# A change to a kernel

A Trainium2 kernel in raw Bass. Each change is traced through the code before it is run; then its result is given, and at the end why.

## The inputs

From the reference program:

~~~python
D_MODEL = 2048
BATCH = 1
SEQ = 256
DEPTH = 1
SB_HEADS = 8
SB_HEAD_DIM = 128
SB_WIDTH = SB_HEADS * SB_HEAD_DIM
Q_BLOCK = 128
S5_WIDTH = 1024
S5_GROUP = 16
S5_GROUPS = S5_WIDTH // S5_GROUP
S5_STATE = 64
ML_HEADS = 4
ML_HEAD_DIM = 256
ML_WIDTH = ML_HEADS * ML_HEAD_DIM
ML_CHUNK = 64
ML_CONV = 4
N_GROUPS = 4
EXPERTS_PER_GROUP = 8
N_EXPERTS = N_GROUPS * EXPERTS_PER_GROUP
TOP_K = 2
EXPERT_FF = 256
EPS = 1e-6
IN_SIZES = (SB_WIDTH, SB_WIDTH, SB_WIDTH,
            S5_WIDTH,
            ML_WIDTH, ML_WIDTH, ML_WIDTH, ML_WIDTH,
            ML_HEADS, ML_HEADS,
            D_MODEL, D_MODEL, D_MODEL)
IN_COLS = sum(IN_SIZES)
HEAD_DIM = 128
BRANCH_WIDTH = D_MODEL // 2
N_BRANCH = 3
PLE_DIM = 256
NORM_EPS = 1e-6
LRU_BLOCK = 64
LRU_BLOCKS = BRANCH_WIDTH // LRU_BLOCK
CONV_WIDTH = 4
LRU_C = 8.0
NSA_HEADS = BRANCH_WIDTH // HEAD_DIM
NSA_KV_HEADS = 2
NSA_GROUP = NSA_HEADS // NSA_KV_HEADS
NSA_KV_WIDTH = NSA_KV_HEADS * HEAD_DIM
CMP_BLOCK = 32
def setup_inputs(seed=0):
    out = dict(first_inputs(seed))
    for name, value in second_inputs(seed + 1).items():
        if name != "x":
            out[name + "_2"] = value
    return out
def setup_inputs(seed=0):
    import zlib
    import numpy as np
    out = dict(_drawn_inputs(seed))
    spreads = {}
    factors = {'norm_mix_g': 8.0,
     'norm_moe_g': 5.444,
     'final_g': 3.04,
     'b_ada': 2.825,
     'ml_conv': 4.292,
     'ml_i_bias': 47.757,
     'ml_f_bias': 3.688,
     's5_lam_re': 64.0,
     's5_lam_im': 63.056,
     's5_log_dt': 64.0,
     's5_b_re': 64.0,
     's5_b_im': 64.0,
     's5_c_re': 64.0,
     's5_c_im': 64.0,
     's5_w_glu': 6.478,
     'moe_b_group': 8.0,
     'moe_b_router': 6.919,
     'ln_gain_2': 3.398,
     'conv_b_2': 2.718,
     'lru_ba_2': 42.013,
     'lru_bx_2': 32.702,
     'cmp_pos_2': 8.0,
     'nsa_q_gain_2': 8.0,
     'nsa_k_gain_2': 8.0,
     'fox_q_gain_2': 8.0,
     'fox_k_gain_2': 8.0,
     'ple_gain_2': 8.0}
    for name, (base, spread) in spreads.items():
        noise = np.random.default_rng([zlib.crc32(name.encode()), seed]).standard_normal(out[name].shape)
        drawn = base * np.exp(spread * noise) if base else spread * noise
        out[name] = jnp.asarray(drawn.astype(out[name].dtype))
    for name, factor in factors.items():
        out[name] = (out[name] * factor).astype(out[name].dtype)
    return out
~~~

## The kernel

This version passes the check below. Parts that the changes do not touch are left out, as marked.

~~~python
import concourse.bass as bass
from concourse import mybir
F32 = mybir.dt.float32
F32R = mybir.dt.float32r
ALU = mybir.AluOpType
ACT = mybir.ActivationFunctionType
AX = mybir.AxisListType.X
ds = bass.ds
P = 128
T = 256
D = 2048
DT = D // P
W = 1024
WT = W // P
CH = 16 * P
# ... lines 16 to 19 left out
SB_SCALE = 128 ** -0.5
ML_SCALE = 256 ** -0.5
N_EXP, N_GRP, PER_GRP = 32, 4, 8
CAP = 32
N_OVER = 15
TEAM = 4
TILES = N_EXP + N_OVER
GROUP = 2 * TEAM
TILE_GROUPS = (TILES + GROUP - 1) // GROUP
PICK_AT = 27
# ... lines 30 to 37 stand in the diff
          ("fox", 32), ("p_c", 8), ("g_c", 16), ("wout2", 16), ("ple", 2), ("pgate", 16)]
BASE, NMAIN = {}, 0
for _name, _n in PHASES:
    BASE[_name] = NMAIN
    NMAIN += _n
NADA = 32
def expert_stream():
    for p, team in enumerate(TEAMS):
        yield from ((tile, c) for c in range(4) for tile in team)
# ... lines 47 to 54 stand in the diff
    return RING_ORDER[i % RING]
B2 = {"kv": 0, "bf": 12, "nsa": 13, "g_a": 45, "g_b": 61, "fox": 77, "g_c": 109}
NB2 = 125
VECS = [("b_ada", 96), ("g_mix", 16), ("g_moe", 16), ("g_fin", 16), ("g_ln2", 16), ("g_ple", 16), ("b2", NB2),
        ("conv2", 8 * 4), ("conv2b", 8), ("lru_ba", 8), ("lru_bx", 8), ("lru_lam", 8), ("conv", 4 * 16),
        ("s5_d", 8), ("b_if", 1), ("b_rt", 1), ("nsa_q", 1), ("nsa_k", 1), ("fox_q", 1), ("fox_k", 1),
        ("quarter", 1), ("one", 1), ("c", 16), ("lam_re", 32), ("lam_im", 32), ("log_dt", 32)]
VC, NV = {}, 0
for _name, _n in VECS:
    VC[_name] = NV
# ... lines 65 to 67 left out
def build(nc, dr):
    B0 = 16512
    top = [B0]
    def sb(name, shape, dt=F32, at=None):
        size = 4
        for s in shape[1:]:
            size *= s
        size = (size + 31) // 32 * 32
        if at is None:
            at = top[0]
            top[0] += size
        return nc.alloc_sbuf_tensor_at(name, shape, dt, offset=at)
    stage = sb("stage", [P, 4, CH])
# ... lines 81 to 87 stand in the diff
    xl = sb("xl", [P, DT, T], F32R)
    ident = sb("ident", [P, P])
    ones = sb("ones", [P, P])
    vec = sb("vec", [P, NV])
    mod = sb("mod", [P, 96])
    a1 = sb("a1", [P, 16])
    a2 = sb("a2", [P, 16])
    cact = sb("cact", [P, 16])
    vtmp = sb("vtmp", [P, 56])
    rinv = sb("rinv", [P, T])
    foxf = sb("foxf", [P, T])
    rms_red = sb("rms_red", [P, T])
    D0 = top[0]
# ... lines 101 to 103 left out
    class Area:
        def __init__(self, at, end):
            self.at, self.end = at, end
        def __call__(self, name, shape, dt=F32):
# ... lines 108 to 110 left out
            b = sb(name, shape, dt, at=self.at)
            self.at += (size + 31) // 32 * 32
            assert self.at <= self.end, (name, self.at, self.end)
            return b
    yh = sb("yh", [P, WT, T], F32R, at=D0)
    yl = sb("yl", [P, WT, T], F32R, at=D0 + 8192)
    yh2 = sb("yh2", [P, WT, T], F32R, at=D0 + 16384)
    yl2 = sb("yl2", [P, WT, T], F32R, at=D0 + 24576)
    dh = sb("dh", [P, DT, T], F32R, at=D0)
    dl = sb("dl", [P, DT, T], F32R, at=D0 + 16384)
    sq = sb("sq", [P, DT, T], at=D0)
    ada_row = sb("ada_row", [P, 2, 512], at=D0)
    sq1 = sb("sq1", [P, DT, T], at=M0)
    hb = sb("hb", [P, DT, T], at=D0 + 16384)
    merged = sb("merged", [P, DT, T], at=M0)
    ptmp1 = sb("ptmp1", [P, DT, T], at=D0 + 16384)
    ptmp2 = sb("ptmp2", [P, DT, T], at=S0)
    ar = Area(D0 + 16384, M0)
    A = {}
    for n, s in [("q", [P, T]), ("k", [P, T]), ("v", [P, T]), ("u", [P, T]), ("soft", [P, 2, T]),
                 ("zm", [P, 2, T]), ("sp", [P, 2, T]), ("w", [P, 2, T]), ("vtok", [P, 2, P]), ("du", [P, T]),
# ... lines 132 to 156 left out
    side_at = [S0 + 14336, S0 + 14336, S0 + 12288, XH0]
    side_buf = [sb(f"side_buf{u}", [P, CH], at=at) for u, at in enumerate(side_at)]
    side_row = [sb(f"side_row{u}", [P, 512], at=at) for u, at in enumerate(side_at)]
    ar = Area(S0, END)
    R = {}
    for n, s in [("lg", [64, T]), ("L", [P, 2, 64]), ("gmax", [P, 2]), ("eg", [P, 2, 4]), ("gsum", [P, 2]),
# ... lines 163 to 166 left out
                 ("pick", [P, 2, 4, 8]), ("cnt", [P, 32]), ("over", [P, 32]), ("first", [P, 32]), ("incl", [P, 32]),
                 ("slot", [P, 2, 32]), ("far", [P, 2, 32]), ("is1", [P, 2, 32]), ("s1", [P, 2]), ("s2", [P, 2]),
                 ("gw", [P, 2, 2]), ("off", [P, 2, 2, len(TEAMS)]), ("iota", [P, T]), ("ltri", [P, P]), ("erow", [P, 32]),
                 ("gofs", [P, len(TEAMS)]), ("xe", [P, N_OVER, 32]), ("xf", [P, N_OVER, 32]), ("eid", [P, N_OVER]),
                 ("pk", [P, 2, T])]:
        R[n] = ar("R_" + n, s)
    slots = ar("R_slots", [P, 2, 2], mybir.dt.int32)
    eidx = ar("R_eidx", [P, N_OVER], mybir.dt.int32)
    live = ar("R_live", [P, N_OVER], mybir.dt.int32)
    assert ar.at <= END
    xt_hi = sb("xt_hi", [P, 2, D], F32R, at=D0)
    xt_lo = sb("xt_lo", [P, 2, D], F32R, at=M0)
    ar = Area(D0 + 16384, M0)
    X = {}
    for n, s, dt in [("ysb", [P, D], F32), ("s", [P, T], F32), ("hid", [P, T], F32), ("hT", [P, 2, P], F32),
# ... lines 182 to 188 stand in the diff
    C = {}
    for n, s, dt in [("kvraw", [P, 12, T], F32), ("kvsq", [P, 4, T], F32), ("xr", [P, 32, 32], F32),
                     ("xrh", [P, 32, 32], F32R), ("xrl", [P, 32, 32], F32R), ("hidc", [P, 4, 32], F32), ("cw2", [P, 4, P], F32),
                     ("pos", [P, 2, 32], F32), ("bf", [P, T], F32)]:
        C[n] = ar("C_" + n, s, dt)
    for i, at in enumerate((S0, S0 + 4096)):
        C[("vrh", "vrl")[i]] = sb("C_" + ("vrh", "vrl")[i], [P, 32, 32], F32R, at=at)
    hid_rows = sb("hid_rows", [32, 2, T], at=S0 + 16384)
    ar = Area(M0, S0)
    for n, s in [("ks", [P, 4, T]), ("vtok", [P, 4, 2, P]), ("q", [P, T]), ("qn", [P, T]), ("ng", [P, 2, T]), ("lg", [P, 2, T]),
# ... lines 199 to 220 left out
    acc = nc.alloc_psum_tensor("acc", [P, 4, 512], F32)
# ... lines 222 to 239 left out
    lo_ready = nc.alloc_semaphore("lo_ready")
    chunk_done = nc.alloc_semaphore("chunk_done")
# ... lines 242 to 306 left out
    ot_used = nc.alloc_semaphore("ot_used")
    xt_done = nc.alloc_semaphore("xt_done")
    xt_h = nc.alloc_semaphore("xt_h")
    xt_l = nc.alloc_semaphore("xt_l")
    pos_done = nc.alloc_semaphore("pos_done")
    pick_ready = nc.alloc_semaphore("pick_ready")
    xg_done = nc.alloc_semaphore("xg_done")
    xg_ready = nc.alloc_semaphore("xg_ready")
    s_ready = nc.alloc_semaphore("s_ready")
    hid_ready = nc.alloc_semaphore("hid_ready")
# ... lines 317 to 322 stand in the diff
    yg_in = nc.alloc_semaphore("yg_in")
    dg_ready = nc.alloc_semaphore("dg_ready")
    comb_done = nc.alloc_semaphore("comb_done")
    slots_ready = nc.alloc_semaphore("slots_ready")
    moe_ev = nc.alloc_semaphore("moe_ev")
    lgt_done = nc.alloc_semaphore("lgt_done")
    rt_d = nc.alloc_semaphore("rt_d")
    rt_a = nc.alloc_semaphore("rt_a")
    hid_t = nc.alloc_semaphore("hid_t")
    c0_d = nc.alloc_semaphore("c0_d")
# ... lines 333 to 345 left out
    vo_m = nc.alloc_semaphore("vo_m")
    vo_ch = nc.alloc_semaphore("vo_ch")
    vb_ch = nc.alloc_semaphore("vb_ch")
    vb_conv = nc.alloc_semaphore("vb_conv")
    vo_s = nc.alloc_semaphore("vo_s")
    vo_h = nc.alloc_semaphore("vo_h")
    vo_l = nc.alloc_semaphore("vo_l")
    load = [nc.alloc_semaphore(f"load{k}") for k in range(4)]
    ADA_TURNS = NADA // 4
    C0_D = 29
# ... lines 356 to 361 stand in the diff
    def _(sp):
        for k in range(4):
            sp.dma_start(stage[:, k, :], dr["ada"][k]).then_inc(load[k], 16)
        with sp.Fori(1, ADA_TURNS) as i:
            for k in range(4):
                sp.wait_ge(ada_used, i * 4 + (k - 3))
                sp.dma_start(stage[:, k, :], dr["ada"][i * 4 + k]).then_inc(load[k], 16)
        for k in range(4):
            sp.wait_ge(ada_used, NADA - 3 + k)
            sp.dma_start(stage[:, k, :], dr["main"][k]).then_inc(load[k], 16)
        def put(k, n):
            sp.wait_ge(hi_ready, n - 3)
            sp.wait_ge(lo_ready, n - 3)
            sp.dma_start(stage[:, k, :], dr["main"][n]).then_inc(load[k], 16)
        kv0 = BASE["kv"]
        with sp.Fori(1, kv0 // 4) as i:
            for k in range(4):
# ... lines 379 to 385 stand in the diff
                sp.wait_ge(expert_used, i - RING + 1)
            elif i < 4:
# ... lines 388 to 405 stand in the diff
            if n < kv0 + 4:
                sp.wait_ge(expert_used, last_in[n % 4] + 1)
            put(n % 4, n)
        with sp.Fori(full // 4, NMAIN // 4) as i:
            for k in range(4):
                put(k, i * 4 + k)
        for n in range(NMAIN // 4 * 4, NMAIN):
            put(n % 4, n)
        for g in range(4):
            sp.wait_ge(ot_used, 16 + 16 + 16 + 4 * g + 4)
            sp.dma_start(dr["out"][:, 4 * g:4 * g + 4, :], x[:, 4 * g:4 * g + 4, :]).then_inc(x_in, 16)
        sp.wait_ge(x_in, 16 * 5)
    def each(eng, base, n, step, i0=0):
# ... lines 419 to 423 left out
        elif full:
# ... lines 425 to 427 left out
            step(*slot(base + j), j)
    def heads(eng, body):
        body(0, None)
        with eng.Fori(1, 8) as i:
            body(i, i - 1)
        body(None, 7)
    @block.gpsimd
    def _(pool):
        def low(k, q, t=None):
            n = q * 4 + k
# ... lines 438 to 448 stand in the diff
            pool.dma_start(y_rows[team[0] * CAP:team[0] * CAP + rows, :], X["ysb"][0:rows, :]).then_inc(y_out, 16)
        pool.wait_ge(y_out, 16 * len(TEAMS))
        for w in range(2):
            for h in range(2):
                pool.indirect_dma_start(yg[:, w, h, :], None, y_rows[:, :],
                                        bass.IndirectOffsetOnAxis(ap=slots[:, w, h:h + 1], axis=0)).then_inc(yg_in, 16)
        each(pool, BASE["kv"], NMAIN - BASE["kv"], low)
    @block.tensor
    def _(pe):
        def mm(o, w, r, start=True, stop=True):
            return pe.matmul(o, w, r, start=start, stop=stop)
        def chunk(k, q, cols, kts, ah, al, mid=None, split=None):
# ... lines 461 to 464 left out
            for c in range(cols):
                o = acc[:, k, c * T:(c + 1) * T]
                for t in range(kts):
                    if split is not None and t % 4 == 0:
                        pe.wait_ge(rms_lo, split + t // 4 + 1)
                    w = w_hi[:, k, (c * kts + t) * P:(c * kts + t + 1) * P]
# ... lines 471 to 474 left out
                if c == 0:
                    pe.wait_ge(lo_ready, n + 1)
                for t in range(kts):
                    last = mm(o, w_lo[:, k % 2, (c * kts + t) * P:(c * kts + t + 1) * P], ah[:, t, :],
                              False, t == kts - 1)
            last.then_inc(chunk_done, 1)
        def wide(k, q, t=None, mid=None, split=None):
            chunk(k, q, 1, DT, xh, xl, mid, split)
# ... lines 483 to 491 left out
        def deep(k, q, t=None):
            chunk(k, q, 1, DT, dh, dl)
# ... lines 494 to 496 left out
        def ada_part(src, t, bank):
            for j in range(4):
                rs = slice(32 * j, 32 * j + 32)
                last = mm(wk[rs, bank, :], cact[:, t:t + 1].to_broadcast([P, 32]), src[:, j * 512:(j + 1) * 512], t == 0, t == DT - 1)
# ... lines 501 to 510 left out
        for i in range(NADA):
            v, t = i // DT, i % DT
            pe.wait_ge(load[i % 4], 16 * (i // 4) + 16)
            ada_part(stage[:, i % 4, :], t, 2 + v).then_inc(ada_used, 1)
            if i == 8:
                pe.wait_ge(vec_in, 16 * 2)
                pe.wait_ge(rms_sq, 1)
                for d in range(DT):
                    last = mm(wk[:, 0, 0:T], ones[:], sq1[:, d, :], d == 0, d == DT - 1)
# ... lines 520 to 529 left out
        def stage_a(g, s):
            def bu(j):
# ... lines 532 to 536 left out
                rs = slice(32 * j, 32 * j + 32)
                mm(wk[:, 2, 0:T], A["bcur"][rs, 0, :], A["u"][rs, :])
                mm(wk[:, 2, T:2 * T], A["bcur"][rs, 1, :], A["u"][rs, :]).then_inc(bu_done, 1)
            def cmm(j):
                rs = slice(32 * j, 32 * j + 32)
# ... lines 542 to 558 left out
            def sums():
                pe.wait_ge(spm_ready, s + 1)
                mm(wk[:, 1, 0:T], A["tri"][:], A["sp"][:, 0, :], True, False)
                mm(wk[:, 1, 0:T], ones[:], A["sp"][:, 1, :], False, True)
                mm(wk[:, 1, T:2 * T], A["tri"][:], A["sp"][:, 1, :]).then_inc(cum_done, 1)
# ... lines 564 to 654 left out
        for i in range(8):
# ... lines 656 to 659 left out
            for j in range(4):
                last = pe.transpose(acc[:, i % 4, j * P:(j + 1) * P], hb[:, 4 * q4 + j, h * P:(h + 1) * P], ident[:])
# ... lines 662 to 671 left out
        def gather(g):
            pe.wait_ge(pick_ready, g + 1)
            for i in range(8):
                n = g * 8 + i
                bank = 2 + i % 2
                if n >= 2:
                    pe.wait_ge(xg_ready, n - 1)
                for j in range(2):
                    t = 2 * i + j
                    o = acc[:, bank, j * T:(j + 1) * T]
                    for h in range(2):
# ... lines 683 to 715 stand in the diff
            if p:
                pe.wait_ge(hT_ready, p)
            for c in range(2):
                last = pe.transpose(acc[:, 1, c * P:c * P + rows], X["hid"][0:rows, c * P:(c + 1) * P], ident[0:rows, 0:rows])
            last.then_inc(turn_done, 1)
        gather(0)
        for p in range(len(TEAMS)):
# ... lines 723 to 729 stand in the diff
            turn(p)
        down(len(TEAMS) - 1)
        pe.wait_ge(dg_ready, 1)
        pe.wait_ge(yg_in, 64)
        pe.wait_ge(moe_ev, len(TEAMS))
        for t in range(DT):
            if t >= 4:
                pe.wait_ge(ot_used, 16 + t - 3)
            for h in range(2):
                for w in range(2):
# ... lines 740 to 743 left out
        for c in range(4):
            wide(*slot(BASE["kv"] + c), split=8 if c == 0 else None)
        each(pe, BASE["kv"] + 4, 8, wide)
# ... lines 747 to 752 left out
        for i, src in enumerate([6, 7, 10, 11]):
            for st in range(2):
                last = pe.transpose(wk[:, 2 + i // 2, (i % 2) * 256 + st * P:(i % 2) * 256 + (st + 1) * P],
                                    C["kvraw"][:, src, st * P:(st + 1) * P], ident[:])
# ... lines 757 to 761 left out
        for kv in range(2):
            if kv:
                pe.wait_ge(c0_d, 13)
                pe.wait_ge(c0_a, 3)
            xrh, xrl = (C["vrh"], C["vrl"]) if kv else (C["xrh"], C["xrl"])
            o = wk[0:32, 1 - kv, 0:T]
            for c in range(4):
                n = BASE["cmp"] + kv * 4 + c
                k = n % 4
                pe.wait_ge(hi_ready, n + 1)
                for t in range(8):
                    w = w_hi[:, k, t * T:(t + 1) * T]
                    mm(o, xrh[:, c * 8 + t, :], w, c == 0 and t == 0, False)
                    mm(o, xrl[:, c * 8 + t, :], w, False, False)
                pe.wait_ge(lo_ready, n + 1)
                for t in range(8):
                    last = mm(o, xrh[:, c * 8 + t, :], w_lo[:, k % 2, t * T:(t + 1) * T], False, c == 3 and t == 7)
                last.then_inc(chunk_done, 1)
# ... lines 780 to 788 left out
        for kv in range(2):
            for j in range(2):
                last = mm(wk[0:16, 3, kv * P:(kv + 1) * P], C["hidc"][:, 2 + j, kv * 16:kv * 16 + 16], C["cw2"][:, 2 + j, :],
# ... lines 792 to 796 left out
        def stage_c(g, s, kv):
# ... lines 798 to 811 left out
            def values():
                pe.wait_ge(c_a, s * NC_A + C_PT)
                o = wk[:, 3, 0:T]
                for i in range(2):
                    mm(o, C["vtok"][:, 2 * i + kv, 0, :], C["pT"][:, i, 0:T], i == 0, False)
                    pe.matmul(wk[:, 3, P:T], C["vtok"][:, 2 * i + kv, 1, :], C["pT"][:, i, T:T + P], start=False, stop=False,
                              skip_group_check=True)
                mm(o, C["vct"][:, kv, :], C["pcT"][:, :], False, True).then_inc(c_p, 1)
# ... lines 820 to 824 left out
            if s is not None:
                pe.wait_ge(c_d, s * NC_D + C_QN)
                for i in range(2):
                    for tt in range(2):
                        mm(wk[:, i, tt * T:(tt + 1) * T], C["qn"][:, tt * P:(tt + 1) * P], C["ks"][:, 2 * i + kv, :])
                for tt in range(2):
                    last = mm(wk[:, 3, T + 16 * tt:T + 16 * tt + 16], C["qn"][:, tt * P:(tt + 1) * P], C["kcn"][:, kv, :])
# ... lines 832 to 888 left out
        for c in range(2):
# ... lines 890 to 892 left out
            pe.wait_ge(lo_ready, n + 1)
            pe.wait_ge(evac_done, n)
            for m in range(8):
                o = wk[:, m // 2, (m % 2) * T:(m % 2 + 1) * T]
                for t in range(2):
                    cs = slice((m * 2 + t) * P, (m * 2 + t + 1) * P)
                    mm(o, w_hi[:, k, cs], G["ph"][:, t, :], t == 0, False)
                    mm(o, w_hi[:, k, cs], G["pl"][:, t, :], False, False)
                    last = mm(o, w_lo[:, k % 2, cs], G["ph"][:, t, :], False, t == 1)
            last.then_inc(chunk_done, 1)
# ... lines 903 to 907 left out
    def _(act):
        def fn(o, i, f, **kw):
            return act.activation(o, i, f, **kw)
        def col(name, i=0):
            if isinstance(i, int):
                return vec[:, VC[name] + i:VC[name] + i + 1]
            return vec[:, ds(i + VC[name], 1)]
        def high(k, q):
            act.wait_ge(load[k], (q + ADA_TURNS) * 16 + 16)
            fn(w_hi[:, k, :], stage[:, k, :], ACT.Copy).then_inc(hi_ready, 1)
        def step(k, q, evac, more=True):
            act.wait_ge(chunk_done, q * 4 + k + 1)
# ... lines 920 to 922 left out
        def to(o, k, f=ACT.Identity, cols=1, **kw):
            def go():
                fn(o, acc[:, k, 0:cols * T], f, **kw).then_inc(evac_done, 1)
            return go
        act.dma_start(vec[:], dr["vec"]).then_inc(c_in, 16)
        act.dma_start(x[:], dr["x"]).then_inc(x_in, 16)
        act.dma_start(ident[:], dr["ident"]).then_inc(vec_in, 16)
        act.dma_start(ones[:], dr["ones"]).then_inc(vec_in, 16)
        act.dma_start(A["mask"][:], dr["mask_strict"]).then_inc(constA_in, 16)
        act.dma_start(A["iota"][:], dr["iota"]).then_inc(constA_in, 16)
        def load_s5(i):
            act.dma_start(A["bcur"][:], dr["s5_b"][i]).then_inc(s5_in, 16)
            act.dma_start(A["craw"][:], dr["s5_c"][i]).then_inc(s5_in, 16)
# ... lines 936 to 941 left out
        def side_load(u, t):
            act.dma_start(side_buf[u][:], dr["ada"][NADA + u * 16 + t]).then_inc(side_in, 16)
# ... lines 944 to 953 left out
        sp = A["s5p"]
        fn(sp[:, 0, :], vec[:, VC["log_dt"]:VC["log_dt"] + 32], ACT.Exp).then_inc(s5a_exp, 1)
        act.wait_ge(s5b_frac, 1)
        fn(sp[:, 3, :], sp[:, 1, :], ACT.Exp).then_inc(s5a_exp, 1)
        act.wait_ge(s5b_frac, 2)
        fn(sp[:, 6, :], sp[:, 4, :], ACT.Sin, scale=TWO_PI).then_inc(s5c_sin, 1)
        fn(sp[:, 7, :], sp[:, 5, :], ACT.Sin, scale=-TWO_PI, bias=col("quarter")).then_inc(s5c_sin, 1)
# ... lines 961 to 982 left out
        act.dma_start(A["tri"][:], dr["tri"]).then_inc(constA_in, 16)
# ... lines 984 to 1025 left out
        def merge_p(p, pt):
            def go(k, q, t):
                step(k, q, lambda: fn(pt[:, ds(t * 2, 2), :] if not isinstance(t, int) else pt[:, 2 * t:2 * t + 2, :],
                                      acc[:, k, :], ACT.Copy).then_inc(evac_done, 1))
            each(act, BASE[p], 8, go)
        def merge_g(g, sg, b2=None, u=None):
            n0 = sg_n[0]
            def go(k, q, t):
                def evac():
# ... lines 1035 to 1037 left out
                    fn(sg[:, k % 2, :], acc[:, k, 0:T], ACT.Sigmoid, **kw).then_inc(evac_done, 1)
# ... lines 1039 to 1068 left out
        act.dma_start(B["mask"][:], dr["mask_incl"]).then_inc(constB_in, 16)
        k, q = slot(BASE["mlif"])
        def evac_rows():
            fn(B["li"][0:4, :], acc[0:4, k, 0:T], ACT.Identity, bias=vec[0:4, VC["b_if"]:VC["b_if"] + 1]).then_inc(row_in, 1)
            fn(B["lf"][0:4, :], acc[32:36, k, 0:T], ACT.Identity, bias=vec[32:36, VC["b_if"]:VC["b_if"] + 1]).then_inc(evac_done, 1)
# ... lines 1074 to 1083 left out
        def stage_b(g, s):
            for j in range(8):
# ... lines 1086 to 1093 left out
                if g is not None:
# ... lines 1095 to 1099 left out
                    elif j < 6:
# ... lines 1101 to 1118 left out
        def wout_step(k, q, t, more=True):
            def evac():
                if not (isinstance(t, int) and t < 2):
                    act.wait_ge(ot_used, t - 1)
                fn(R["ot"][:, k % 2, :], acc[:, k, 0:T], ACT.Identity,
                   scale=mod[:, ds(t + 32, 1)] if not isinstance(t, int) else mod[:, 32 + t:33 + t]).then_inc(evac_done, 1)
# ... lines 1125 to 1132 left out
        for name, src in [("tri", "tri_small"), ("ltri", "tri_below"), ("erow", "expert_row"), ("gofs", "group_row"),
                          ("iota", "iota")]:
            act.dma_start(R[name][:], dr[src]).then_inc(constR_in, 16)
        k, q = slot(BASE["router"])
        step(k, q, lambda: fn(R["lg"][:], acc[0:64, k, 0:T], ACT.Identity, bias=vec[0:64, VC["b_rt"]:VC["b_rt"] + 1]).then_inc(evac_done, 1), False)
        for i in range(8):
            act.wait_ge(xt_done, i + 1)
            fn(xt_hi[:, i // 4, (i % 4) * 512:(i % 4 + 1) * 512], acc[:, i % 4, :], ACT.Copy).then_inc(xt_h, 1)
        act.wait_ge(rt_d, 3)
        fn(R["eg"][:], R["eg"][:], ACT.Exp).then_inc(rt_a, 1)
        act.wait_ge(rt_d, 19)
        fn(R["ex"][:], R["ex"][:], ACT.Exp).then_inc(rt_a, 1)
# ... lines 1145 to 1168 stand in the diff
            high(*slot(n))
        rms_root(3)
        rms_affine(3, x, lambda t: col("g_fin", t))
        rms_root(4)
        affine_split(4, 48, lambda t: col("g_ln2", t))
        def go(k, q, t):
            b = col("b2", t + B2["kv"])
            o = C["kvraw"][:, t, :]
            step(k, q, lambda: fn(o, acc[:, k, 0:T], ACT.Identity, bias=b).then_inc(evac_done, 1))
        act.wait_ge(rms_lo, 12)
        for name, src in [("mask", "mask_neg"), ("mcmp", "mask_cmp"), ("pos", "pos"), ("cw2", "cmp_w2")]:
            act.dma_start(C[name][:], dr[src]).then_inc(constC_in, 16)
        act.dma_start(C["wab"][:], dr["lru_w"][0]).then_inc(wab_in, 16)
        each(act, BASE["kv"], 12, go)
        k, q = slot(BASE["bf"])
        def evac_bf():
            fn(C["bf"][0:24, :], acc[0:24, k, 0:T], ACT.Sigmoid, bias=vec[0:24, VC["b2"] + 12:VC["b2"] + 13])
            fn(foxf[0:8, :], acc[32:40, k, 0:T], ACT.Identity, bias=vec[32:40, VC["b2"] + 12:VC["b2"] + 13]).then_inc(evac_done, 1)
# ... lines 1187 to 1199 left out
        for kv in range(2):
            for c in range(4):
                n = BASE["cmp"] + kv * 4 + c
                k, q = slot(n)
                act.wait_ge(chunk_done, n + 1)
                if c == 3:
                    for ct in range(2):
                        cs = slice(ct * P, (ct + 1) * P)
                        fn(hid_rows[:, kv, cs], wk[0:32, 1 - kv, cs], ACT.Silu).then_inc(evac_done, 1)
# ... lines 1209 to 1215 left out
        def stage_c(g, s, kv):
# ... lines 1217 to 1231 left out
            if g is not None:
                k, q = slot(base_c + 1, g)
                b = col("b2", g * 4 + (B2["nsa"] + 1))
                def evac():
                    fn(C["ng"][:, 0, :], acc[:, k, 0:T], ACT.Identity, bias=b)
                    fn(C["ng"][:, 1, :], acc[:, k, 0:T], ACT.Sigmoid, bias=b).then_inc(evac_done, 1)
                step(k, q, evac)
            if s is not None:
# ... lines 1240 to 1243 left out
                fn(C["th"][:], C["ri"][:, 0, :], ACT.Tanh,
                   scale=C["sp4"][:, s:s + 1] if isinstance(s, int) else C["sp4"][:, ds(s, 1)]).then_inc(c_a, 1)
                if g is not None:
                    act.dma_start(C["wab"][:], dr["lru_w"][g]).then_inc(wab_in, 16)
# ... lines 1248 to 1256 left out
            if g is not None:
                k, q = slot(base_c + 3, g)
                b3 = col("b2", g * 4 + (B2["nsa"] + 3))
                def evac():
                    fn(C["lg"][:, 0, :], acc[:, k, 0:T], ACT.Identity, bias=b3)
                    fn(C["lg"][:, 1, :], acc[:, k, 0:T], ACT.Sigmoid, bias=b3).then_inc(evac_done, 1)
# ... lines 1263 to 1276 left out
        act.dma_start(E["mask"][:], dr["mask_neg"]).then_inc(constE_in, 16)
# ... lines 1278 to 1283 left out
        def stage_d(g, s):
# ... lines 1285 to 1304 left out
            if g is not None:
# ... lines 1306 to 1309 left out
                def evac():
                    fn(E["fg"][:, 0, :], acc[:, k, 0:T], ACT.Identity, bias=b)
                    fn(E["fg"][:, 1, :], acc[:, k, 0:T], ACT.Sigmoid, bias=b).then_inc(evac_done, 1)
# ... lines 1313 to 1318 left out
        act.dma_start(G["po"][:], dr["p"]).then_inc(constP_in, 16)
# ... lines 1320 to 1322 left out
        def go(k, q, t):
            def evac():
                act.wait_ge(ot_used, t + (n0 - 1))
                fn(G["sg"][:, k % 2, :], acc[:, k, 0:T], ACT.Copy).then_inc(evac_done, 1)
# ... lines 1327 to 1335 left out
        def last_gate(k, q, t, more=True):
            def evac():
                act.wait_ge(ot_used, t + (n0 + 16 - 1))
                fn(G["sg"][:, k % 2, :], acc[:, k, 0:T], ACT.Sigmoid).then_inc(evac_done, 1)
# ... lines 1340 to 1346 left out
    def _(dve):
# ... lines 1348 to 1357 left out
        def vcol(name, i=0):
            if isinstance(i, int):
                return vec[:, VC[name] + i:VC[name] + i + 1]
            return vec[:, ds(i + VC[name], 1)]
        class Count:
# ... lines 1363 to 1367 left out
            def check(self):
                assert self.n == self.per, (self.n, self.per)
        MUL, ADD, SUB, MAX, MIN = ALU.mult, ALU.add, ALU.subtract, ALU.max, ALU.min
        INV2PI = 0.15915494309189535
        C1, C2, C3 = 6.28125, 0.0019350051879882812, 3.019916050561733e-07
        def rms(c, src):
            if c > 1:
                tt(sq[:], src[:], src[:], MUL).then_inc(vo_d, 1)
# ... lines 1376 to 1382 left out
            for g in range(4):
                gs = slice(4 * g, 4 * g + 4)
                tt(hb[:, gs, :], src[:, gs, :], rinv[:].unsqueeze(1).to_broadcast([P, 4, T]), MUL).then_inc(rms_scaled, 1)
        def split_lo(src, n0):
            for g in range(4):
                gs = slice(4 * g, 4 * g + 4)
                dve.wait_ge(rms_hi, n0 + g + 1)
                tt(xl[:, gs, :], src[:, gs, :], xh[:, gs, :].bitcast(F32), SUB).then_inc(rms_lo, 1)
        def free(i, *sems):
            for n, sem in enumerate(sems):
# ... lines 1393 to 1453 left out
        def modulation(v, n=1):
            dve.wait_ge(ada_sum, v + n)
            cs = slice(16 * v, 16 * (v + n))
            tt(mod[:, cs], wk[:, 1, cs], vec[:, VC["b_ada"] + 16 * v:VC["b_ada"] + 16 * (v + n)], ADD).then_inc(mod_ready, 1)
# ... lines 1458 to 1465 left out
        def tables(s):
            b3 = [P, 4, T]
            done = Count(5, s)
            phase = s5[:, 4, ds(s * 4, 4)].unsqueeze(2).to_broadcast(b3)
# ... lines 1470 to 1480 left out
        def stage_a(g, s):
# ... lines 1482 to 1484 left out
            i32 = lambda n, k=4: s5[:, n, ds(s * 4, k)]
# ... lines 1486 to 1499 left out
            def rotate(j):
# ... lines 1501 to 1515 left out
                r = s5[:, 3, ds(s * 4 + j, 1)].to_broadcast([P, T])
# ... lines 1517 to 1529 left out
            stt(A["sp"][:], A["zm"][:], 0.0, A["soft"][:], MAX, ADD).then_inc(vo_ch, 1)
            dve.wait_ge(vo_ch, done.next())
            tt(A["sp"][:], A["sp"][:], A["mask"][:], MUL).then_inc(spm_ready, 1)
# ... lines 1533 to 1574 left out
        r4 = slice(0, 4)
# ... lines 1576 to 1598 left out
        def stage_b(g, s):
            if s is not None:
                done = Count(B_N, s)
                ts(B["rm"][r4, :, :], B["rows"][r4, :, :], ident[0:4, ds(s, 1)], MUL).then_inc(rm_ready, 1)
                dve.wait_ge(bc_done, s + 1)
                for st in range(2):
                    ins = ts(B["dm"][:, st, :], wk[:, 1, 0:T], B["gcol"][:, ds(s + 4 * st, 1)], ADD, 0.0, MIN)
# ... lines 1606 to 1623 left out
            if s is not None:
# ... lines 1625 to 1639 left out
                cp(yh[:, ds(s * 2, 2), :], B["y"][:]).then_inc(vb_ch, 1)
                dve.wait_ge(vb_ch, done.next())
                tt(yl[:, ds(s * 2, 2), :], B["y"][:], yh[:, ds(s * 2, 2), :].bitcast(F32), SUB).then_inc(by_ready, 1)
# ... lines 1643 to 1670 left out
        for i in range(8):
            dve.wait_ge(xt_h, i + 1)
            cs = slice((i % 4) * 512, (i % 4 + 1) * 512)
            tt(xt_lo[:, i // 4, cs], acc[:, i % 4, :], xt_hi[:, i // 4, cs].bitcast(F32), SUB).then_inc(xt_l, 1)
# ... lines 1675 to 1712 left out
        assert done.n == 19, done.n
# ... lines 1714 to 1731 left out
        assert done.n == 26, done.n
# ... lines 1733 to 1737 left out
        assert done.n == PICK_AT, done.n
# ... lines 1739 to 1747 left out
        step(ts(R["over"][:], R["cnt"][:], CAP + 0.5, ALU.is_gt))
        for j in range(2, T // CAP):
            step(stt(R["over"][:], R["cnt"][:], CAP * j + 0.5, R["over"][:], ALU.is_gt, ADD))
        step(dve.tensor_tensor_scan(R["incl"][:], ones[:, 0:1].to_broadcast([P, 32]), R["over"][:], 0.0, MUL, ADD))
        step(tt(R["first"][:], R["incl"][:], R["over"][:], SUB))
        step(stt(R["cnt"][:], R["first"][:], float(CAP), R["erow"][:], MUL, SUB))
        step(ts(R["cnt"][:], R["cnt"][:], float(CAP * (N_EXP - 1)), ADD))
        step(ts(R["far"][:], pos, CAP - 0.5, ALU.is_gt))
# ... lines 1756 to 1769 left out
        for w in range(2):
            sw = R["s1"] if w == 0 else R["s2"]
            step(cp(slots[:, w, :], sw[:]))
            for h in range(2):
                step(stt(R["off"][:, w, h, :], R["gofs"][:], -1.0, sw[:, h:h + 1].to_broadcast([P, len(TEAMS)]), MUL, ADD))
# ... lines 1775 to 1793 left out
        step(ts(live[:], R["iota"][:, 0:N_OVER], R["incl"][:, 31:32], ALU.is_lt))
        step(tt(R["xf"][:], R["incl"][:].unsqueeze(1).to_broadcast(b7), over_row, ALU.is_gt))
        step(tt(R["xe"][:], R["xe"][:], R["xf"][:], MUL))
        step(tt(R["xe"][:], R["xe"][:], R["erow"][:].unsqueeze(1).to_broadcast(b7), MUL))
        step(red(R["eid"][:], R["xe"][:], ADD))
        ts(eidx[:], R["eid"][:], 1.0 / CAP, MUL).then_inc(slots_ready, 1)
        pick_rows(1)
        for p, team in enumerate(TEAMS):
            rows = CAP * len(team)
            dve.wait_ge(s_ready, p + 1)
# ... lines 1804 to 1814 stand in the diff
                ins = ts(dg[:, w, h, :], ident[:], R["gw"][:, w, h:h + 1], MUL)
        ins.then_inc(dg_ready, 1)
        dve.wait_ge(mod_ready, 7)
        for t in range(DT):
            dve.wait_ge(comb_done, t + 1)
            stt(x[:, t, :], wk[:, t % 4, 0:T], mod[:, 80 + t:81 + t], x[:, t, :], MUL, ADD).then_inc(ot_used, 1)
        dve.wait_ge(ot_used, 16 + 16)
        rms(3, x)
        dve.wait_ge(rms_affine_done, 48)
        rms(4, x)
# ... lines 1825 to 1827 left out
        kv0 = BASE["kv"]
        KR, SQ, XR = C["kvraw"], C["kvsq"], C["xr"]
        dve.wait_ge(evac_done, kv0 + 4)
        dve.memset(XR[:], 0.0).then_inc(c0_d, 1)
        dve.wait_ge(c0_d, done.next())
        def blocks(kv):
            for a in range(2):
                for hd in range(2):
                    src = KR[:, 2 * kv + hd, 16 * a:16 * a + 240].rearrange("p (b c) -> p c b", c=16)
                    tt(XR[:, 16 * a:16 * a + 16, 16 * hd:16 * hd + 15], src,
                          C["pos"][:, kv, 16 * a:16 * a + 16].unsqueeze(2).to_broadcast([P, 16, 15]), ADD).then_inc(c0_d, 1)
                    dve.wait_ge(c0_d, done.next())
            hi, lo = (C["vrh"], C["vrl"]) if kv else (C["xrh"], C["xrl"])
# ... lines 1841 to 1846 left out
        dve.wait_ge(evac_done, kv0 + 12)
# ... lines 1848 to 1887 left out
        assert done.n == C0_D, done.n
        base_c = BASE["nsa"]
        def stage_c(g, s):
# ... lines 1891 to 1936 left out
            for i, (a, gi) in enumerate(((0, 1), (2, 2), (4, 0))):
                gate = C["gt"][:, :, ds(s * 3 + gi, 1)]
# ... lines 1939 to 1995 left out
        def stage_d(g, s):
# ... lines 1997 to 1999 left out
            ts(E["rm"][:], E["c"][:], ident[0:8, ds(s, 1)], MUL, -1.0, MUL).then_inc(d_d, 1)
# ... lines 2001 to 2008 left out
            for j in range(2):
                stt(E["cb"][:, j, :], wk[:, 2, 0:T], E["ccol"][:, j, ds(s, 1)], E["mask"][:, j, :], ADD, ADD).then_inc(d_d, 1)
# ... lines 2011 to 2063 left out
def _tiles(w, kt):
# ... lines 2065 to 2068 left out
    return t.reshape(-1, P, CH)
def _cols(v):
    return v.reshape(-1, P).T
def _layout(i):
    import numpy as np
    f = np.float32
    main = np.empty((NMAIN, P, CH), f)
    a = {}
    def put(name, w, kt=DT, at=0):
        t = _tiles(w, kt)
        main[BASE[name] + at:BASE[name] + at + len(t)] = t
    def padded(w, parts):
        o = np.zeros((w.shape[0], P), f)
        for to, frm, n in parts:
# ... lines 2083 to 2090 left out
    ada = i["w_ada"][0].reshape(DT, P, 6, CH).transpose(2, 0, 1, 3)
# ... lines 2092 to 2102 left out
    moe = np.empty((N_EXP, 6, P, CH), f)
    moe[:, 0:4] = np.concatenate([w1, w3], -1).reshape(N_EXP, 4, 4, P, 512).transpose(0, 1, 3, 2, 4).reshape(N_EXP, 4, P, CH)
    moe[:, 4:6] = w2.reshape(N_EXP, 2, P, D)
    a["moe"] = moe.reshape(N_EXP * 6, P, CH)
# ... lines 2107 to 2110 left out
    put("kv", w[:, 3072:4608])
# ... lines 2112 to 2114 left out
    for n, name in enumerate(("g_a", "g_b", "g_c")):
        put(name, w[:, 9760 + n * D:9760 + (n + 1) * D])
    for n, name in enumerate(("p_a", "p_b", "p_c")):
        put(name, i["w_branch_2"][0, n], WT)
    for kv in range(2):
        at = BASE["cmp"] + 4 * kv
        main[at:at + 4] = i["cmp_w1_2"][0, kv].reshape(4, 8, P, T).transpose(0, 2, 1, 3).reshape(4, P, CH)
# ... lines 2122 to 2125 left out
    a["ada"] = np.ascontiguousarray(ada).reshape(6 * DT, P, CH)
    vec = np.zeros((P, NV), f)
    def v(name, val, rows=slice(None)):
# ... lines 2129 to 2131 left out
    for name, src in (("g_mix", "norm_mix_g"), ("g_moe", "norm_moe_g"), ("g_ln2", "ln_gain_2"), ("g_ple", "ple_gain_2"),
# ... lines 2133 to 2135 left out
        v(name, _cols(i[src][0]))
# ... lines 2137 to 2144 left out
    v("b_if", i["ml_i_bias"][0][:, None], slice(0, 4))
    v("b_if", i["ml_f_bias"][0][:, None], slice(32, 36))
    v("b_rt", i["moe_b_group"][0][:, None], slice(0, 4))
    v("b_rt", i["moe_b_router"][0][:, None], slice(32, 64))
# ... lines 2149 to 2157 left out
    for c, part in enumerate(("re", "im")):
        bm = i["s5_b_" + part][0].reshape(8, 4, 2, 64, 16)
        cm = i["s5_c_" + part][0].reshape(8, 4, 2, 16, 64)
# ... lines 2161 to 2166 left out
    for m, name in enumerate(("lru_wa_2", "lru_wx_2")):
# ... lines 2168 to 2174 left out
    a["x"] = chan(i["x"][0], DT)
# ... lines 2176 to 2187 left out
    a["expert_row"] = np.tile(CAP * np.arange(N_EXP, dtype=f), (P, 1))
    a["group_row"] = np.tile(TEAM * CAP * np.arange(len(TEAMS), dtype=f), (P, 1))
# ... lines 2190 to 2194 left out
def kernel(**inputs):
# ... lines 2196 to 2200 left out
    dr = {k: nc.dram_tensor("in_" + k, v.shape, F32, kind="ExternalInput").ap() for k, v in arrays.items()}
    dr["out"] = nc.dram_tensor("out_0", (P, DT, T), F32, kind="ExternalOutput").ap()
    build(nc, dr)
# ... lines 2204 to 2206 left out
~~~

## The check

Each version is built for the chip and then run in the instruction-level simulator with its race detector on. The run must end, and the outputs must be finite and agree with the reference within bounds. A version can fail by a data race, a semaphore race, a deadlock, NaN or inf, wrong values, a read of memory that it has not written, or a refusal by the build. The simulator fills memory that was never written with NaN and refuses most reads of bytes that still belong to an earlier tile.

## Change 1, to the kernel above

~~~diff
--- before.py
+++ after.py
@@ -30,8 +30,8 @@
 TEAM_ORDER = [0, 1, 8, 2, 3, 9, 4, 5, 10, 6, 11, 7]
 TEAMS = [tuple(t for t in range(TEAM * q, TEAM * q + TEAM) if t < TILES) for q in TEAM_ORDER]
 assert len(TEAMS) == 2 * TILE_GROUPS
-RING = 10
-RING_ORDER = [2, 3, 0, 1, 6, 7, 4, 5, 8, 9]
+RING = 8
+RING_ORDER = [2, 3, 0, 1, 6, 7, 4, 5]
 N_CMP, CMP_PAD = 15, 16
 PHASES = [("sb", 32), ("p_sb", 8), ("g_sb", 16), ("glu", 4), ("p_s5", 8), ("g_s5", 16), ("mlif", 1),
           ("ml", 32), ("p_ml", 8), ("g_ml", 16), ("wout", 16), ("router", 1), ("kv", 12), ("bf", 1), ("cmp", 8), ("nsa", 32), ("p_a", 8), ("g_a", 16), ("p_b", 8), ("g_b", 16),
@@ -47,8 +47,11 @@
         if p:
             yield from ((tile, c) for c in (4, 5) for tile in TEAMS[p - 1])
     yield from ((tile, c) for c in (4, 5) for tile in TEAMS[-1])
-EXPERT = list(expert_stream())
+EXPERT = [tc for tc in expert_stream() if tc[0] < N_EXP]
 EXPERT_AT = {tc: i for i, tc in enumerate(EXPERT)}
+OVER = [tc for tc in expert_stream() if tc[0] >= N_EXP]
+OVER_AT = {tc: i for i, tc in enumerate(OVER)}
+OVER_TEAMS = [p for p, team in enumerate(TEAMS) if team[0] >= N_EXP]
 N_CHUNKS = len(EXPERT)
 assert BASE["kv"] % 4 == 2
 def ring_of(i):
@@ -81,7 +84,8 @@
     w_hi = sb("w_hi", [P, 4, CH], F32R)
     w_lo = sb("w_lo", [P, 2, CH], F32R)
     ring = sb("ring", [P, RING, CH], at=B0)
-    assert top[0] == B0 + RING * CH * 4
+    over_lo = sb("over_lo", [P, 2, CH], at=B0 + RING * CH * 4)
+    assert top[0] == B0 + (RING + 2) * CH * 4
     x = sb("x", [P, DT, T])
     XH0 = top[0]
     xh = sb("xh", [P, DT, T], F32R)
@@ -182,7 +186,8 @@
                      ("pick_at", [P, 2, GROUP * CAP], F32R)]:
         X[n] = ar("X_" + n, s, dt)
     pick_at = X["pick_at"]
-    xg = sb("xg", [P, 2, GROUP, DT, CAP], at=XH0)
+    xg = sb("xg", [P, GROUP, DT, CAP], at=XH0)
+    over_hi = sb("over_hi", [P, 2, CH], at=XH0 + 2 * CH * 4)
     yg = sb("yg", [P, 2, 2, D], at=XH0)
     dg = sb("dg", [P, 2, 2, P], at=D0)
     ar = Area(D0, M0)
@@ -317,6 +322,9 @@
     turn_done = nc.alloc_semaphore("turn_done")
     hT_ready = nc.alloc_semaphore("hT_ready")
     expert_used = nc.alloc_semaphore("expert_used")
+    over_clear = nc.alloc_semaphore("over_clear")
+    over_used = nc.alloc_semaphore("over_used")
+    over_in = [nc.alloc_semaphore(f"over_in{k}") for k in range(TEAM)]
     ring_in = [nc.alloc_semaphore(f"ring_in{k}") for k in range(RING)]
     y_out = nc.alloc_semaphore("y_out")
     pick_half = nc.alloc_semaphore("pick_half")
@@ -356,6 +364,10 @@
     NC_D, NC_A, C_UC, C_QN, C_P, C_PT = 42, 13, 6, 9, 27, 12
     ND_D, ND_A, D_QN, D_P, D_PT = 19, 5, 9, 16, 5
     y_rows = nc.dram_tensor("y_rows", (TILES * CAP, D), F32).ap()
+    def over_buf(a):
+        return over_lo[:, a, :] if a < 2 else over_hi[:, a - 2, :]
+    def taken(tile, c):
+        return (expert_used, EXPERT_AT[tile, c] + 1) if tile < N_EXP else (over_used, OVER_AT[tile, c] + 1)
     block_cm = nc.Block()
     block = block_cm.__enter__()
     @block.sync
@@ -379,7 +391,6 @@
                 put(k, i * 4 + k)
         for n in range(kv0 // 4 * 4, kv0):
             put(n % 4, n)
-        over, used = {}, {}
         for i, (tile, c) in enumerate(EXPERT):
             r = ring_of(i)
             if i >= RING:
@@ -388,18 +399,8 @@
                 sp.wait_ge(hi_ready, kv0 - 3 + i)
                 sp.wait_ge(lo_ready, kv0 - 3 + i)
             else:
-                sp.wait_ge(chunk_done, kv0 - 3 + (i - 4) if i < 8 else kv0 - 9 + i)
-            if tile < N_EXP:
-                sp.dma_start(ring[:, r, :], dr["moe"][tile * 6 + c]).then_inc(ring_in[r], 16)
-            else:
-                if tile not in over:
-                    if not over:
-                        sp.wait_ge(slots_ready, 1)
-                    j = tile - N_EXP
-                    over[tile] = sp.value_load(eidx[0:1, j:j + 1], min_val=0, max_val=N_EXP - 1)
-                    used[tile] = sp.value_load(live[0:1, j:j + 1], min_val=0, max_val=1)
-                src = dr["moe"][ds(over[tile] * 6 + c, 1)].rearrange("o p c -> (o p) c")
-                sp.dma_start(ring[:, r, :], src, cond=used[tile]).then_inc(ring_in[r], 16)
+                sp.wait_ge(chunk_done, kv0 - 3 + (i - 4))
+            sp.dma_start(ring[:, r, :], dr["moe"][tile * 6 + c]).then_inc(ring_in[r], 16)
         last_in = {ring_of(i): i for i in range(N_CHUNKS)}
         full = kv0 // 4 * 4 + 8
         for n in range(kv0, full):
@@ -438,11 +439,16 @@
             pool.wait_ge(hi_ready, n + 1)
             if not isinstance(n, int) or n >= 2:
                 pool.wait_ge(chunk_done, n - 1)
-            pool.tensor_tensor(w_lo[:, k % 2, :], stage[:, k, :], w_hi[:, k, :].bitcast(F32),
-                               ALU.subtract).then_inc(lo_ready, 1)
+            for part in range(4):
+                cs = slice(part * 512, (part + 1) * 512)
+                last = pool.tensor_tensor(w_lo[:, k % 2, cs], stage[:, k, cs], w_hi[:, k, cs].bitcast(F32), ALU.subtract)
+            last.then_inc(lo_ready, 1)
         for k in range(4):
             low(k, 0)
         each(pool, 4, BASE["kv"] - 4, low)
+        pool.wait_ge(chunk_done, BASE["kv"])
+        pool.memset(over_lo[:], 0.0).then_inc(over_clear, 1)
+        pool.memset(over_hi[:], 0.0).then_inc(over_clear, 1)
         for p, team in enumerate(TEAMS):
             pool.wait_ge(moe_ev, p + 1)
             rows = CAP * len(team)
@@ -683,33 +689,37 @@
                         mm(o, xt_hi[:, h, t * P:(t + 1) * P], pick_at[:, h, :], h == 0, False)
                         last = mm(o, xt_lo[:, h, t * P:(t + 1) * P], pick_at[:, h, :], False, h == 1)
                 last.then_inc(xg_done, 1)
-        def arrive(tile, c):
-            i = EXPERT_AT[tile, c]
-            pe.wait_ge(ring_in[ring_of(i)], 16 * (i // RING) + 16)
-            return ring[:, ring_of(i), :]
+        def arrive(p, a, c):
+            tile = TEAMS[p][a]
+            if tile < N_EXP:
+                i = EXPERT_AT[tile, c]
+                pe.wait_ge(ring_in[ring_of(i)], 16 * (i // RING) + 16)
+                return ring[:, ring_of(i), :]
+            pe.wait_ge(over_in[a], 16 * (OVER_TEAMS.index(p) * 6 + c) + 16)
+            return over_buf(a)
         def up(p):
             team = TEAMS[p]
             g = p // 2
             pe.wait_ge(xg_ready, 8 * g + 8)
             for c in range(4):
-                w = [arrive(tile, c) for tile in team]
+                w = [arrive(p, a, c) for a in range(len(team))]
                 for j in range(4):
                     for a, tile in enumerate(team):
-                        last = mm(acc[a * CAP:(a + 1) * CAP, 0, :], xg[:, g % 2, p % 2 * TEAM + a, 4 * c + j, :],
+                        last = mm(acc[a * CAP:(a + 1) * CAP, 0, :], xg[:, p % 2 * TEAM + a, 4 * c + j, :],
                                   w[a][:, j * 512:(j + 1) * 512], c == 0 and j == 0, c == 3 and j == 3)
-                last.then_inc(expert_used, len(team))
+                last.then_inc(taken(team[0], 0)[0], len(team))
         def down(p):
             team = TEAMS[p]
             pe.wait_ge(hT_ready, p + 1)
             if p:
                 pe.wait_ge(moe_ev, p)
             for c in range(2):
-                w = [arrive(tile, 4 + c) for tile in team]
+                w = [arrive(p, a, 4 + c) for a in range(len(team))]
                 for j in range(4):
                     js = slice(j * 512, (j + 1) * 512)
                     for a, tile in enumerate(team):
                         last = mm(wk[a * CAP:(a + 1) * CAP, j, :], X["hT"][:, c, a * CAP:(a + 1) * CAP], w[a][:, js], c == 0, c == 1)
-                last.then_inc(expert_used, len(team))
+                last.then_inc(taken(team[0], 0)[0], len(team))
         def turn(p):
             rows = CAP * len(TEAMS[p])
             pe.wait_ge(hid_ready, p + 1)
@@ -723,7 +733,7 @@
             if p:
                 pe.wait_ge(hid_ready, p)
             up(p)
-            if p % 2 == 0 and p // 2 + 1 < TILE_GROUPS:
+            if p % 2 and p // 2 + 1 < TILE_GROUPS:
                 gather(p // 2 + 1)
             if p:
                 down(p - 1)
@@ -1145,24 +1155,53 @@
         def rows_in(g):
             for i in range(8):
                 act.wait_ge(xg_done, g * 8 + i + 1)
-                fn(xg[:, g % 2, :, 2 * i:2 * i + 2, :].rearrange("p a t c -> p t a c"),
+                fn(xg[:, :, 2 * i:2 * i + 2, :].rearrange("p a t c -> p t a c"),
                    acc[:, 2 + i % 2, :].rearrange("p (t a c) -> p t a c", t=2, a=GROUP), ACT.Copy).then_inc(xg_ready, 1)
         def rows_out(p):
             rows = CAP * len(TEAMS[p])
-            act.wait_ge(expert_used, EXPERT_AT[TEAMS[p][-1], 5] + 1)
+            act.wait_ge(*taken(TEAMS[p][-1], 5))
             if p:
                 act.wait_ge(y_out, 16 * p)
             fn(X["ysb"][0:rows, :], wk[0:rows, :, :].rearrange("p a b -> p (a b)"), ACT.Copy).then_inc(moe_ev, 1)
+        over_at = {}
+        def over_load(d, c):
+            team = TEAMS[OVER_TEAMS[d]]
+            if c:
+                act.wait_ge(*taken(team[-1], c - 1))
+            elif d:
+                act.wait_ge(*taken(TEAMS[OVER_TEAMS[d - 1]][-1], 5))
+            for a, tile in enumerate(team):
+                if not c:
+                    at = slice(tile - N_EXP, tile - N_EXP + 1)
+                    over_at[tile] = (act.value_load(eidx[0:1, at], min_val=0, max_val=N_EXP - 1),
+                                     act.value_load(live[0:1, at], min_val=0, max_val=1))
+                expert, used = over_at[tile]
+                act.dma_start(over_buf(a), dr["moe"][ds(expert * 6 + c, 1)].rearrange("o p c -> (o p) c"),
+                              cond=used).then_inc(over_in[a], 16)
         rows_in(0)
+        act.wait_ge(slots_ready, 1)
+        act.wait_ge(over_clear, 2)
+        over_load(0, 0)
         for p, team in enumerate(TEAMS):
+            if p in OVER_TEAMS:
+                for c in range(1, 4):
+                    over_load(OVER_TEAMS.index(p), c)
             rows = CAP * len(team)
-            act.wait_ge(expert_used, EXPERT_AT[team[-1], 3] + 1)
+            act.wait_ge(*taken(team[-1], 3))
             if p:
                 act.wait_ge(hid_ready, p)
             fn(X["s"][0:rows, :], acc[0:rows, 0, 0:T], ACT.Silu).then_inc(s_ready, 1)
-            if p % 2 == 0 and p // 2 + 1 < TILE_GROUPS:
+            if p in OVER_TEAMS:
+                over_load(OVER_TEAMS.index(p), 4)
+            if p % 2 and p // 2 + 1 < TILE_GROUPS:
                 rows_in(p // 2 + 1)
-            if p:
+            if p - 1 in OVER_TEAMS:
+                d = OVER_TEAMS.index(p - 1)
+                over_load(d, 5)
+                rows_out(p - 1)
+                if d + 1 < len(OVER_TEAMS):
+                    over_load(d + 1, 0)
+            elif p:
                 rows_out(p - 1)
         rows_out(len(TEAMS) - 1)
         for n in range(BASE["kv"], BASE["kv"] + 4):
@@ -1804,11 +1843,11 @@
             if p:
                 dve.wait_ge(turn_done, p)
             tt(X["hid"][0:rows, :], X["s"][0:rows, :], acc[0:rows, 0, T:2 * T], MUL).then_inc(hid_ready, 1)
-            if p % 2 == 0 and p // 2 + 2 < TILE_GROUPS:
+            if p % 2 and p // 2 + 2 < TILE_GROUPS:
                 pick_rows(p // 2 + 2)
             dve.wait_ge(turn_done, p + 1)
             if p:
-                dve.wait_ge(expert_used, EXPERT_AT[TEAMS[p - 1][-1], 5] + 1)
+                dve.wait_ge(*taken(TEAMS[p - 1][-1], 5))
             cp(X["hT"][:, :, 0:rows], acc[:, 1, 0:T].rearrange("p (a b) -> p a b", a=2)[:, :, 0:rows]).then_inc(hT_ready, 1)
         for w in range(2):
             for h in range(2):
~~~

### Trace

1. Hunks in order.
 - Constants: `RING` 10→8, and slots 8 and 9 leave `RING_ORDER`.
 - Streams: `EXPERT` is filtered to tiles below 32; `OVER`, `OVER_AT` and `OVER_TEAMS` are new.
 - SBUF: `over_lo` lies after the ring, `xg` loses its double buffer, `over_hi` sits at `XH0 + 2*CH*4`.
 - Semaphores: `over_clear`, `over_used` and `over_in[4]` are new.
 - Helpers: `over_buf` and `taken`.
 - SP: the overflow branch and its `slots_ready` wait go, and so does the `i < 8` conditional.
 - Pool: `low` becomes four subtractions; two memsets are added.
 - PE: `arrive(p, a, c)`, single `xg`, `taken` semaphores, gather on odd p.
 - ACT: `rows_in`, `rows_out`, `over_load` and a new loop order.
 - DVE: `pick_rows` on odd p, and a `taken` wait before the `hT` copy.

2. Addresses. CH is 2048, so a slot is 8192 bytes. stage (4), w_hi (4) and w_lo (2) make ten slots from B0. The ring of 8 covers stage and w_hi; `over_lo` starts at slot 8, exactly w_lo. The assert gives 8+2=10 and holds. `xg` is 8·16·32·4 = 16384 bytes at XH0, which is xh; `over_hi` starts 16384 bytes later and is 16384 long, exactly xl. No overlap and no growth.

3. Teams. With 47 tiles, `TEAM_ORDER` puts q=8 at p=2, 9 at p=5, 10 at p=8 and 11 at p=10; p=11 is q=7, tiles 28 to 31. `OVER_TEAMS` is [2,5,8,10]. Team 10 has tiles 44 to 46, three of them. `EXPERT` has 192 entries and `OVER` 90.

4. SP entry into the ring. The phases sum to kv0=158, so the last four chunks 154..157 use banks 2,3,0,1. i=0 takes slot 2 and waits `hi_ready` and `lo_ready` for 155, which is chunk 154 done in stage 2. i=4 takes slot 6 (w_hi 2) on `chunk_done` 155; i=7 takes slot 5 (w_hi 1) on 158. Chunk 157 is bank 1, so each matches. The removed arm served slots 8 and 9 only. From i=8, `expert_used` ≥ i-7 frees chunk i-8, and `arrive` expects 16*(i//8)+16, one increment per turn.

5. Pool `low`. Does `lo_ready` on the fourth part cover the first three? Each Q7 core takes its share of the instructions in order; the GPSIMD page of the Trainium skill states that a core begins N+1 when its share of N is finished, and that completion needs all eight cores with writes drained. The four parts touch disjoint columns and read nothing from each other, so its warning about cross-core reads does not bite. The last completion covers all four.

6. Memsets. `over_lo` overlays w_lo, whose last reader is chunk 157; `pool.wait_ge(chunk_done, BASE["kv"])` is 158 and covers it. That same chunk is the router's, the last reader of xl before the experts. ACT's `act.wait_ge(over_clear, 2)` orders both memsets before the first DMA. Ahead of the memsets Pool waits for nothing ACT does after that point, so no cycle arises. A DMA skipped by `cond` leaves zeros or an earlier expert's weights, both finite; the removed SP code also used a conditional DMA with an awaited increment.

7. Register loads. `eidx` and `live` are written before `slots_ready`, and ACT waits for it before its first `value_load`. The loads move from SP to ACT, 30 in all as before. The skill gives no ACT register limit and the allocator is not shown; a refusal there cannot be established. ACT may issue HWDGE DMAs, and these are plain copies without cast. Pool's later use of `slots` loses SP's wait, but `slots_ready` → ACT → `moe_ev` → Pool still orders it.

8. `expert_used` totals. up(0) gives 16, up(1) 32, down(0) 40. `taken(3,5)` asks 40. At p=2 the over team increments `over_used`; then down(1) brings `expert_used` to 48, and `EXPERT_AT[7,5]+1` is 48. up(3) brings it to 64, which the ACT wait for tile 11 asks. Both streams follow PE order: up(p), then down(p-1).

9. Over buffers, first trip. `over_load(0,0)` needs no wait. At p=2 ACT loads c=1,2,3 after `over_used` 4, 8, 12, while PE runs up(2) and increments by 4 after each c. Then ACT waits 16, writes `s`, and loads c=4. At p=3 PE does up(3), gather(2), down(2). down c=0 waits `over_in` ≥ 16·4+16=80, supplied at p=2; it raises `over_used` to 20, which `over_load(0,5)` awaits. PE then waits 96 and raises 24, freeing `rows_out(2)` and `over_load(1,0)`. Each over_in semaphore has one DMA in flight, because the next waits for PE's use of the former.

10. Middle trip p=5, both odd and over. ACT: loads c=1..3, `s`, c=4, `rows_in(3)`, `rows_out(4)`. PE: up(5), gather(3), down(4), turn(5). gather(3) needs only rows_in's releases, and ACT reaches those after waiting just for up(5). At p=6 c=5 waits 24+20=44, and down(5) supplies it. No cycle.

11. Last trip. Is c=5 of the last over team ever loaded, given that it is issued only on the next p? The last over team is p=10, not 11; p=11 satisfies `p - 1 in OVER_TEAMS` and issues `over_load(3,5)`. down(10) asks 16·(18+5)+16=384 of `over_in[0..2]`, 24 increments, all issued. Increments of 3 give 72+18=90, and `taken(46,5)` asks 90.

12. Single `xg`. up(2g) and up(2g+1) read it; `gather(g+1)` follows up(2g+1) on PE, and ACT overwrites `xg` only after that gather's `xg_done`. Matmuls complete in program order by the tensor page, so the reads are over. The next up waits `xg_ready` 8g+8. Gathers come at p=1,3,5,7,9 for groups 1..5; p=11 is excluded.

13. `pick_rows`. Groups 0 and 1 come before the loop, then 2..5 at p=1,3,5,7. gather(2) at p=3 finds group 2. The body of `pick_rows` is left out; if it waits for the prior gather, at p=1 that is gather(1), placed after up(1) and before turn(1). DVE publishes `hid_ready` before it and waits for `turn_done` after it, so PE and ACT can advance.

14. Exit. `rows_out(11)` asks `expert_used` 192; down(11) follows down(10) on PE, so over buffers are drained too. ACT's `high` into w_hi and, through `hi_ready`, Pool's `low` into w_lo come after that. SP refills stage on `last_in` of slots 0..3. `yg` overlays `xg` and `over_hi` but waits for every `y_out`, hence `moe_ev` 12. DVE's hT copy waits on the semaphore that down(p-1) raises.

15. Weighing. No fault survives. The riskiest access is the DMA into `over_buf` while PE consumes it, closed by `act.wait_ge(*taken(team[-1], c - 1))`. The residual risk is ACT's register use and the hidden body of `pick_rows`. The forecast is a pass.

Verdict before the run: it passes the check (chance of passing: 82 in 100).

### Result

The version passed the check. It also gave the right result on a Trainium2 chip.

## Why change 1 passed

A near version read memory that it had not written, or went out of bounds:

~~~text
RuntimeError: Attempt to read data for sbuf tensor over_lo_53 (id: 10) accessed memory that's potentially conflicting with
  - w_lo_51 (line 82, 
~~~

From that version to this one:

~~~diff
--- before.py
+++ after.py
@@ -323,4 +323,5 @@
     hT_ready = nc.alloc_semaphore("hT_ready")
     expert_used = nc.alloc_semaphore("expert_used")
+    over_clear = nc.alloc_semaphore("over_clear")
     over_used = nc.alloc_semaphore("over_used")
     over_in = [nc.alloc_semaphore(f"over_in{k}") for k in range(TEAM)]
@@ -439,9 +440,14 @@
             if not isinstance(n, int) or n >= 2:
                 pool.wait_ge(chunk_done, n - 1)
-            pool.tensor_tensor(w_lo[:, k % 2, :], stage[:, k, :], w_hi[:, k, :].bitcast(F32),
-                               ALU.subtract).then_inc(lo_ready, 1)
+            for part in range(4):
+                cs = slice(part * 512, (part + 1) * 512)
+                last = pool.tensor_tensor(w_lo[:, k % 2, cs], stage[:, k, cs], w_hi[:, k, cs].bitcast(F32), ALU.subtract)
+            last.then_inc(lo_ready, 1)
         for k in range(4):
             low(k, 0)
         each(pool, 4, BASE["kv"] - 4, low)
+        pool.wait_ge(chunk_done, BASE["kv"])
+        pool.memset(over_lo[:], 0.0).then_inc(over_clear, 1)
+        pool.memset(over_hi[:], 0.0).then_inc(over_clear, 1)
         for p, team in enumerate(TEAMS):
             pool.wait_ge(moe_ev, p + 1)
@@ -1175,4 +1181,5 @@
         rows_in(0)
         act.wait_ge(slots_ready, 1)
+        act.wait_ge(over_clear, 2)
         over_load(0, 0)
         for p, team in enumerate(TEAMS):
~~~

The easiest place to break is a skipped overflow load. `act.dma_start(over_buf(a), ..., cond=used)` writes nothing when `live` is 0, yet `over_in[a]` still advances and `up` and `down` multiply by the whole buffer. `over_lo` lies exactly on `w_lo`, and `over_hi` on `xl`, so without a write under the new names those bytes still belong to the old tensors.

`pool.memset(over_lo[:], 0.0)` and the `over_hi` memset supply that write. `pool.wait_ge(chunk_done, BASE["kv"])`, that is 158, puts them after the last `w_lo` reader. `act.wait_ge(over_clear, 2)` puts both before the first load.

The near version lacks these lines. Its message names a read of `over_lo` conflicting with `w_lo`; the reader is likely a PE matmul after a skipped load, since the message names no instruction. The same diff splits the subtraction in `low` into four parts; the message does not bear on that split, and the split without the memsets is not run.

The deciding rule, that most reads under another name of bytes that still belong to an earlier tensor are refused, comes from the check's description and the message. Before the change, overflow chunks used `ring`, whose ten slots were first filled by unconditional loads of tiles 0 to 3. The passing version also gave the right result on the chip.

The trace in hindsight. The forecast was right. Step 6 decided it: memsets after `chunk_done` 158, loads after `over_clear` 2, and skipped loads leaving finite bytes. Step 15 chose the refill of `over_buf` as riskiest, while the near run broke on a read of `over_lo`, likely after a skipped load.

Step 10 is false: "gather(3) needs only rows_in's releases". It also runs `pe.wait_ge(pick_ready, g + 1)`, which asks 4; `pick_rows(3)` is issued at p=3, so no cycle follows.

The body of `pick_rows` (step 13) and the router's reads of `xl` (step 6) rested on left-out lines, the register limit (step 7) on the allocator, which is not shown. The pass settles that the build accepts ACT's 30 `value_load` calls and that this order completes.

To carry over. When conditional DMAs move into a new buffer laid over an older tensor, check that something writes the whole buffer unconditionally under its new name, after the old tensor's last reader and before the first conditional load.
